# A change to a kernel

A Trainium2 kernel in raw Bass. Each change is traced through the code before it is run; then its result is given, and at the end why.

## The inputs

From the reference program:

~~~python
D_MODEL = 1024
BATCH = 1
SEQ = 256
DEPTH = 2
GRID_W = 64
CTX_LEN = 256
N_MIXERS = 2
N_A_LAYERS = (DEPTH + N_MIXERS - 1) // N_MIXERS
N_B_LAYERS = DEPTH // N_MIXERS
DN_ALPHA = (2.0 * DEPTH) ** 0.25
DN_BETA = (8.0 * DEPTH) ** -0.25
LN_EPS = 1e-5
CHUNK = 128
ROWS_PER_CHUNK = CHUNK // GRID_W
A_WIDTH = D_MODEL
A_HEADS = 8
A_GROUP = A_WIDTH // A_HEADS
GLA_HEADS = 4
GLA_DK = D_MODEL // 2 // GLA_HEADS
GLA_DV = D_MODEL // GLA_HEADS
GLA_QK = GLA_HEADS * GLA_DK
GLA_V = GLA_HEADS * GLA_DV
GLA_GATE_RANK = 16
GLA_TAU = 16.0
GLA_CHUNK = 64
GLA_IN = 2 * GLA_QK + 2 * GLA_V + 2 * GLA_GATE_RANK
PEER_HEADS = 8
PEER_NKEYS = 128
PEER_EXPERTS = PEER_NKEYS * PEER_NKEYS
PEER_QDIM = 128
PEER_HALF = PEER_QDIM // 2
PEER_TOPK = 16
PEER_BLOCK = 128
CHUNK_2 = 64
PE_DIM = 256
EPS = 1e-6
M_HEADS = 4
M_DK = 256
M_DV = 256
M_QK = M_HEADS * M_DK
M_V = M_HEADS * M_DV
CONV_K = 4
R_HEADS = 4
R_DK = 256
R_DV = 512
R_QK = R_HEADS * R_DK
R_V = R_HEADS * R_DV
def setup_inputs(seed=0):
    out = dict(first_inputs(seed))
    for name, value in second_inputs(seed + 1).items():
        if name != "x":
            out[name + "_2"] = value
    return out
def setup_inputs(seed=0):
    import zlib
    import numpy as np
    out = dict(_drawn_inputs(seed))
    spreads = {}
    factors = {'ctx': 3.191,
     'c_ctx': 4.461,
     'b_mod': 3.118,
     'a_norm_g': 8.0,
     'a_norm_b': 8.0,
     'a_b_s': 22.276,
     'b_w_gate': 2.992,
     'b_gate_bias': 8.0,
     'b_gn_g': 36.356,
     'conv_b_2': 8.0,
     'm_norm_g_2': 3.063,
     'r_norm_g_2': 2.778,
     'b_ff2_2': 3.299,
     'norm3_g_2': 14.737}
    for name, (base, spread) in spreads.items():
        noise = np.random.default_rng([zlib.crc32(name.encode()), seed]).standard_normal(out[name].shape)
        drawn = base * np.exp(spread * noise) if base else spread * noise
        out[name] = __import__('jax').numpy.asarray(drawn.astype(out[name].dtype))
    for name, factor in factors.items():
        out[name] = (out[name] * factor).astype(out[name].dtype)
    return out
~~~

## The kernel

This version passes the check below. Parts that the changes do not touch are left out, as marked.

~~~python
from collections import namedtuple
from math import prod
from contextlib import ExitStack, contextmanager
import numpy as np
import concourse.bass as bass
from concourse import mybir
F32 = mybir.dt.float32
F32R = mybir.dt.float32r
U32 = mybir.dt.uint32
I32 = mybir.dt.int32
ALU = mybir.AluOpType
ACT = mybir.ActivationFunctionType
AX_X = mybir.AxisListType.X
P = 128
D = 1024
DB = D // P
SEQ = 256
DEPTH = 2
# ... lines 19 to 21 left out
NC = 512
PAIR = 2
A_HEADS = 8
GLA_HEADS, GLA_DK, GLA_DV, GLA_RANK, GLA_TAU, GLA_CHUNK = 4, 128, 256, 16, 16.0, 64
GLA_QK = GLA_HEADS * GLA_DK
# ... lines 27 to 30 left out
SPREAD = 1.25
LAST_TILES = (1, 0)
AHEAD, MOD_SPREAD = -12, 3.5
# ... lines 34 to 39 stand in the diff
class Steps:
    def __init__(self, engine, sem):
        self.engine, self.sem, self.n = engine, sem, 0
# ... lines 43 to 58 left out
def matmul(k, out, lhsT, rhs, first, last):
    return k.nc.tensor.matmul(out, lhsT, rhs, start=first, stop=last)
# ... lines 61 to 92 left out
        def sem(name):
            made.append(ctx.enter_context(k.nc.semaphore(name)))
            return made[-1]
# ... lines 96 to 110 left out
        sem(n) for n in ("cond_landed", "acted_set", "b_mod_landed", "m_clear", "sums_clear", "mod_used", "mod_taken",
                         "mod_rows_stored")]
# ... lines 113 to 175 left out
def first_mix(k, sem, x, h, buf, given_landed, conditioned):
    H, K = PEER_HEADS, PEER_KEYS
    nc, given = k.nc, k.given
    V, S = nc.vector, nc.scalar
    LANDING, SPLITS = 4, 5
# ... lines 181 to 188 left out
        sem(n) for n in ("h_rows_landed", "v_rows_landed", "ws_landed", "n_rows_landed", "g_row_landed", "m_rows_landed",
                         "keys_landed", "keys_clear")]
    chunk_high, chunk_low, chunk_used = [sem(n) for n in ("mix_high", "mix_low", "mix_used")]
    h1_set, turned, turn_high, turn_low, acted, taken, q_taken = [
        sem(n) for n in ("h1_set", "mix_turned", "mix_turn_high", "mix_turn_low", "acted", "mix_taken", "q_taken")]
    spread_set, root_set, v_set, spatial_done, y_set, h2_set = [
        sem(n) for n in ("mix_spread", "mix_root", "v_set", "spatial_done", "mix_y_set", "h2_set")]
# ... lines 196 to 201 left out
    hold = buf.hold
    bs = hold(bs=[P, A_HEADS])
    stats, moments, spread, root, inverse = hold(stats=[P, 4, 2, 6], moments=[P, 4, 2], spread=[P, 4], root=[P, 4],
                                                 inverse=[P, 4])
    x_stats, x_moments, x_spread, x_root, x_inverse = hold(
        x_stats=[P, 4, 2, 6], x_moments=[P, 4, 2], x_spread=[P, 4], x_root=[P, 4], x_inverse=[P, 4])
# ... lines 208 to 256 left out
        for j, part in enumerate((4, 3)):
# ... lines 258 to 267 left out
    def pe_turns(pe, s):
        if s == 0:
# ... lines 270 to 272 left out
            for j in range(4):
                mm = matmul(k, k.psum[:, j, :], k.ones[32 * j:32 * j + 1, :], conditioned.m[32 * j:32 * j + 1, 0, :], True, True)
# ... lines 275 to 284 left out
        for n, (t, half, at) in enumerate(TURNS_Y):
            yield at
            pe.wait_ge(y_set, 4 * s + n + 1)
# ... lines 288 to 456 left out
    def dve_v_norm(dve, step, s):
# ... lines 458 to 466 left out
        V.tensor_scalar(spread[:, 0:2], moments[:, 0:2, 1], LN_EPS, None, ALU.add).then_inc(spread_set, 1)
# ... lines 468 to 479 left out
    def dve_gates(dve, s):
        for n, (t, half, at) in enumerate(SPATIAL):
# ... lines 482 to 488 left out
            last.then_inc(y_set, 1)
# ... lines 490 to 501 left out
    def dve_out(dve, step, s):
        for g in (4, 5):
            span = slice((g - 4) * NC, (g - 3) * NC)
            for t in range(2):
# ... lines 506 to 512 left out
                V.tensor_tensor(part, k.psum[:, bank_of(s, g, t), :], g_row[:, span], ALU.mult).then_inc(taken, 1)
# ... lines 514 to 565 left out
def second_mix(k, sem, x, h, buf, before, chosen):
    H, DV, QK, K = GLA_HEADS, GLA_DV, GLA_QK, PEER_KEYS
    nc, given = k.nc, k.given
    V, S = nc.vector, nc.scalar
# ... lines 570 to 574 left out
    LANDING = 3
# ... lines 576 to 587 left out
        sem(n) for n in ("masks_landed", "wg_landed", "w2_landed", "late_landed", "g1_landed",
                         "gla_keys_landed")]
    keys_clear, wg_clear, ones_set, unit_clear = [sem(n) for n in ("gla_keys_clear", "wg_clear", "ones_set", "unit_clear")]
    chunk_high, chunk_low, chunk_used, lat_taken, pass_done = [
        sem(n) for n in ("gla_high", "gla_low", "gla_used", "lat_taken", "gla_pass_done")]
    spread_set, root_set, h1_set, turned, turn_high, turn_low, act_taken, dve_taken = [
        sem(n) for n in ("gla_spread", "gla_root", "gla_h1_set", "gla_turned", "gla_turn_high", "gla_turn_low",
                         "gla_act_taken", "gla_dve_taken")]
    wg_high, wg_low, low_sums, low_set, z_done, z_set, abs_set, exp_set, log_set, g_set = [
        sem(n) for n in ("wg_high", "wg_low", "low_sums", "gates_low_set", "z_done", "z_set", "gla_abs_set", "gla_exp_set",
                         "gla_log_set", "g_set")]
    ctx_sums, ctx_exp, ctx_keys, state_sums, state_set, decay_sums, decay_set, far_set = [
        sem(n) for n in ("ctx_sums", "ctx_exp", "ctx_keys", "state_sums", "state_set", "decay_sums", "decay_set", "far_set")]
    unit_sums, unit_exp, unit_keys, unit_turned, q_copied, k_copied, unit_scores, att_set, updates, stepped, o_done, o_set = [
        sem(n) for n in ("unit_sums", "unit_exp", "unit_keys", "unit_turned", "q_copied", "k_copied", "unit_scores",
                         "att_set", "unit_updates", "stepped", "o_done", "o_set")]
    y_set, y_inverse_set, y_scaled, h2_set, q_rows_set, q_turned, q_taken, scored = [
        sem(n) for n in ("gla_y_set", "y_inverse_set", "y_scaled", "gla_h2_set", "q_rows_set", "q_turned", "gla_q_taken",
                         "gla_scored")]
# ... lines 607 to 616 left out
    hold = buf.hold
    member, gain, decay, chain = hold(member=[P, 2], gain=[P, DB], decay=[P, 4, H, 2], chain=[P, 4, H, 2])
    prefix, suffix, after_in, before_in = [masks[:, n, :] for n in range(4)]
    after, before_, every = [ctx_masks[:, n, :] for n in range(3)]
    stats, moments, spread, root, inverse = hold(stats=[P, 4, 2, 6], moments=[P, 4, 2], spread=[P, 4], root=[P, 4],
# ... lines 622 to 624 left out
    x_stats, x_moments, x_spread, x_root, x_inverse = hold(
# ... lines 626 to 639 left out
        of = PASSES[p][0]
# ... lines 641 to 668 left out
        for at, part, src, _ in LINES:
# ... lines 670 to 733 left out
        for j, bank in enumerate(banks):
# ... lines 735 to 741 left out
        for n, (at, part, _, _) in enumerate(LINES):
# ... lines 743 to 790 left out
    def pe_units(pe):
        for u, (d, t) in enumerate(UNITS):
# ... lines 793 to 813 left out
            for a in range(H):
                for c in range(2):
                    span = slice(a * P + c * GLA_CHUNK, a * P + (c + 1) * GLA_CHUNK)
# ... lines 817 to 850 left out
        of, t = PASSES[p]
        bank = p % 2
# ... lines 853 to 872 left out
        of, t = PASSES[QUERIES[i]]
# ... lines 874 to 967 left out
        of, t = PASSES[QUERIES[i]]
# ... lines 969 to 989 left out
        for j, bank in enumerate(banks):
            act.wait_ge(z_done, first + j + 1)
            S.copy(g[:, t % 2, j * QK:(j + 1) * QK], k.psum[:, bank, :]).then_inc(z_set, 1)
    def act_logs(act, e, first, count):
# ... lines 994 to 996 left out
        for n in range(count):
            act.wait_ge(exp_set, first + n + 1)
            S.activation(e[:, n, :], e[:, n, :], ACT.Ln, bias=k.ones[:, 0:1]).then_inc(log_set, 1)
    def act_spread(act):
        for n, (_, _, _, to) in enumerate(LINES):
# ... lines 1002 to 1089 left out
    def high(act, n):
# ... lines 1091 to 1101 left out
        if SLOT_OF[n] == 9:
            act.wait_ge(y_set, 2)
        if SLOT_OF[n] == 10:
            act.wait_ge(h2_set, 2)
        to = slots[SLOT_OF[n]].high
# ... lines 1107 to 1204 left out
        of, t = PASSES[QUERIES[i]]
# ... lines 1206 to 1240 left out
    def sums(dve, step, t):
# ... lines 1242 to 1263 left out
        V.tensor_scalar(spread[:, t:t + 1], moments[:, t, 1:2], LN_EPS, None, ALU.add).then_inc(spread_set, 1)
# ... lines 1265 to 1281 left out
        for n, bank in enumerate(banks):
# ... lines 1283 to 1358 left out
    def dve_units(dve, step):
# ... lines 1360 to 1363 left out
        for u, (d, t) in enumerate(UNITS):
# ... lines 1365 to 1386 left out
            for n in range(UPDATES[u][1] - UPDATES[u][0]):
# ... lines 1388 to 1391 left out
                for a in range(H):
                    of, span = k.psum[:, 6 + a // 2, a % 2 * DV:(a % 2 + 1) * DV], slice(a * DV, (a + 1) * DV)
# ... lines 1394 to 1411 left out
        to = slots[SLOT_OF[n]]
# ... lines 1413 to 1434 left out
    def vector(dve, step, first_pick):
# ... lines 1436 to 1447 left out
        def read_out(j):
# ... lines 1449 to 1462 left out
            last.then_inc(y_set, 1)
            dve.wait_ge(root_set, 5 + j)
            dve.wait_ge(y_set, j + 1)
            V.reciprocal(y_inverse[:, t, :], y_root[:, t, :]).then_inc(y_inverse_set, 1)
        def take(p):
            of, t = PASSES[p]
            span = slice((of - 3) * NC, (of - 2) * NC)
# ... lines 1470 to 1474 left out
            V.tensor_tensor(part, k.psum[:, p % 2, :], g1_row[:, span], ALU.mult).then_inc(dve_taken, 1)
# ... lines 1476 to 1556 left out
    def x_norm(step, t):
# ... lines 1558 to 1560 left out
        step.mark(V.scalar_tensor_tensor(x[:, t, :], x[:, t, :], x_inverse[:, t:t + 1], late[:, 3, :], ALU.mult, ALU.add))
# ... lines 1562 to 1583 left out
    H = PEER_HEADS
    G = len(tiles) * H
    V, S = k.nc.vector, k.nc.scalar
    e = Kit()
    iota_set, places_set, rows_used, dots_done, exp_asked, exp_done, shares_set, gelu_done, weighed, diag_set, summed = [
        chosen_sems(k, sem)[n] for n in ("iota_set", "places_set", "rows_used", "dots_done", "exp_asked", "exp_done",
                                         "shares_set", "gelu_done", "weighed", "diag_set", "summed")]
# ... lines 1591 to 1764 left out
Part = namedtuple("Part", "name blocks groups channels biased lag")
Chunk = namedtuple("Chunk", "part group pair last at")
PARTS = (Part("qk", 8, 4, True, False, 4), Part("vo", 8, 4, False, True, 4),
         Part("rqk", 8, 4, True, False, 4), Part("rv", 8, 4, False, True, 4),
         Part("rg", 8, 4, False, True, 4), Part("gates", 8, 4, False, True, 4),
         Part("bm", 8, 2, False, False, 4), Part("br", 16, 2, False, False, 3), Part("out", 8, 2, False, False, 3),
         Part("pw", 2, 2, False, False, 3), Part("ff1", 8, 8, True, False, 4), Part("ff2", 32, 2, False, False, 3), Part("pe", 8, 2, False, False, 3))
LANDING, SPLITS, BIAS_ROWS = 6, 4, 3
# ... lines 1773 to 1776 left out
    for part in PARTS:
# ... lines 1778 to 1783 left out
N_BIASED = sum(part.groups for part in PARTS if part.biased)
GROUP_OF = {(c.part.name, c.group): c.at for c in CHUNKS}
BIASED_OF = {at: n for n, at in enumerate(c.at for c in CHUNKS if c.part.biased and c.last)}
# ... lines 1787 to 1792 left out
IN_AT = 4 * D + 2 * HEADS
IN_STARTS = {"qk": 0, "vo": 2 * D, "rqk": IN_AT, "rv": IN_AT + 2 * D, "rg": IN_AT + 4 * D, "gates": IN_AT + 6 * D}
# ... lines 1795 to 1797 left out
    layer, c = n // N_CHUNKS, CHUNKS[n % N_CHUNKS]
    given, part = k.given, c.part
    if part.name in IN_STARTS:
# ... lines 1801 to 1812 left out
def second_block(k, x, out, ahead):
    H = HEADS
    nc, given = k.nc, k.given
    V, S = nc.vector, nc.scalar
    at = IN_AT
    END = DEPTH * N_CHUNKS
    with ExitStack() as ctx:
        def sem(name):
            return ctx.enter_context(nc.semaphore(name))
        chunk_landed = ahead.chunk_landed
        bias_landed = [sem(f"bias_landed{n}") for n in range(BIAS_ROWS)]
# ... lines 1824 to 1835 left out
        ff_biased = sem("ff_biased")
        gate_high, gate_split, gate_sums, abs_set, exp_set, more_set, log_set, m_set, least_set, gate_turned, gate_cols_set = [
# ... lines 1838 to 1845 stand in the diff
        merged_set, f_high_set, f_set, pt_high_set, pt_set, out_set, out_stored = [
            sem(n) for n in ("merged_set", "f_high_set", "f_set", "pt_high_set", "pt_set", "out_set", "out_stored")]
        def hold(**shapes):
            return ctx.enter_context(buffers(k, **shapes))
# ... lines 1850 to 1853 left out
        first = dict(
            gap=[P, SPLITS * PAIR * NC], weights_low=(pair, F32R), hT_high=(turned_rows, F32R), hT_low=(turned_rows, F32R),
            warm=[P, 1], bias_rows=[P, BIAS_ROWS, NC], wide_row=[P, D], decay=[P, H, 3 * P], cos=[P, SEQ], sin=[P, SEQ],
            wgs_high=(gates_in, F32R), wgs_low=(gates_in, F32R),
            r_weight=[P, 2, 3 * P], stats=[P, 8, 2, 6], moments=[P, 8, 2], spread=[P, 8], root=[P, 8], inverse=[P, 8],
            x_stats=[P, 2, 2, 6], x_moments=[P, 2, 2], x_spread=[P, 2], x_root=[P, 2], x_inverse=[P, 2],
            gate_cols=[P, 16], den=[P, H, 2], den_inverse=[P, H, 2], inverse_diag=[P, 2, P], inverse_row=[P, SEQ])
        taken = sum(-(-prod((shape[0] if isinstance(shape, tuple) else shape)[1:]) // 16) * 16 for shape in first.values())
        shared = [dict(gap=[P, taken], **plan) for plan in (
            dict(yrT_low=([P, 16, SEQ], F32R)),
            dict(a1=[P, 2, SEQ], a2=[P, 2, SEQ], logs=[P, 2, 3 * P], weight=[P, 2, 3 * P]),
            dict(pw=[P, 2, D], relu=[P, 2, 4 * SEQ]), dict(rg=[P, H, 2, NC]))]
        assert taken + 4 * D <= LEAD
        weights_high = ahead.weights_high
        ((_, weights_low, hT_high, hT_low, warm, bias_rows, wide_row, decay, cos, sin, wgs_high, wgs_low,
          r_weight, stats, moments, spread, root, inverse, x_stats, x_moments, x_spread, x_root, x_inverse, gate_cols, den,
          den_inverse, inverse_diag, inverse_row), (_, yrT_low), (_, a1, a2, logs, weight), (_, pw, relu), (_, rg), _) = share(
            first, *shared, dict(lead=[P, LEAD]))
        weights, hT, wgs = Split(weights_high, weights_low), Split(hT_high, hT_low), Split(wgs_high, wgs_low)
        hold(landing=[P, LANDING, PAIR, NC], cols=[P, DEPTH, N_COLS], wg=[P, DEPTH, DB, 2 * H])
        pick_row, past = hold(pick_row=[P, H, P], past=[P, SEQ])
        with split_buffers(k, "f", [P, D_FF // P, SEQ]) as f:
            pass
        rraw, yrT_high, raw = share(dict(rraw=[P, 16, SEQ]), dict(yrT_high=([P, 16, SEQ], F32R)),
# ... lines 1878 to 1884 stand in the diff
        ymT, yrT, pTs = Split(ymT_high, ymT_low), Split(yrT_high, yrT_low), Split(pT_high, pT_low)
        y = x[:, 2:4, :]
        square = x[:, 2, :]
# ... lines 1888 to 1893 stand in the diff
            n = layer * N_GROUPS + GROUP_OF[name, group]
            engine.wait_ge(emptied[n % 2], n // 2 + 1)
# ... lines 1896 to 1898 left out
        def _(sp):
            for n in range(END):
# ... lines 1901 to 1910 left out
                if c.part.biased and c.last:
                    biased = layer * N_BIASED + BIASED_OF[c.at]
                    if biased >= BIAS_ROWS:
                        before = [m for m in BIASED_OF if BIASED_OF[m] == (biased - BIAS_ROWS) % N_BIASED][0] \
                            + (biased - BIAS_ROWS) // N_BIASED * N_GROUPS
                        sp.wait_ge(emptied[before % 2], before // 2 + 1)
                    first = {"vo": 2 * D, "rv": at + 2 * D, "rg": at + 4 * D, "gates": at + 6 * D}[c.part.name] + g * NC
                    sp.dma_start(bias_rows[:, biased % BIAS_ROWS, :],
                                 given["b_in_2"][layer][first:first + NC].partition_broadcast(P))\
                      .then_inc(bias_landed[biased % BIAS_ROWS], 16)
# ... lines 1921 to 1933 left out
        def token_products(bank, lhs, w, c, tiles=range(2)):
            for t in tiles:
                for b in range(PAIR):
                    mm = split_matmul(k, k.psum[:, bank + t, :],
                                      lhs.part(slice(None), c.pair * PAIR + b, slice(t * P, (t + 1) * P)),
                                      w.part(slice(None), b), c.pair == 0 and b == 0, c.last and b == PAIR - 1)
            return mm
        def channel_products(bank, rhs, w, c):
            for m in range(4):
                to = k.psum[:, bank + m // 2, m % 2 * SEQ:(m % 2 + 1) * SEQ]
                for b in range(PAIR):
                    mine, tokens = w.part(slice(None), b, slice(m * P, (m + 1) * P)), rhs.part(slice(None), c.pair * PAIR + b)
# ... lines 1946 to 1958 left out
        def pe_inverse_row(pe, n):
            pe.wait_ge(inverse_diag_set, n + 1)
            for t in range(2):
                mm = matmul(k, k.psum[:, 5, t * P:(t + 1) * P], k.ones[:, :], inverse_diag[:, t, :], True, True)
            mm.then_inc(inverse_sums, 1)
        def pe_gates(pe):
            for layer in range(DEPTH):
# ... lines 1966 to 1969 left out
                for b in range(DB):
                    mm = split_matmul(k, k.psum[0:GATE_ROWS, 4, 0:SEQ], wgs.part(slice(None), layer, b), hT.part(slice(None), b),
# ... lines 1972 to 1981 left out
        def causal_blocks(w):
            return (0, w[:, 0:P], 0, True), (1, w[:, P:SEQ], 0, False), (1, w[:, SEQ:3 * P], 1, True)
        def causal_scores(bank, x_blocks, a):
            for s, (to, queries) in enumerate(((slice(0, SEQ), slice(0, SEQ)), (slice(SEQ, 3 * P), slice(P, SEQ)))):
# ... lines 1986 to 1989 left out
        def pe_heads(pe):
            for layer in range(DEPTH):
                for a in range(H + 1):
                    yield layer * N_CHUNKS + 30 + 6 * a
                    if a == 0:
                        pe.wait_ge(gate_cols_set, layer + 1)
                        pe.wait_ge(more_landed, 80)
# ... lines 1997 to 2007 stand in the diff
                        pe.wait_ge(conv_acted, layer * 4 + (2 if a < 2 else 4))
                        if a >= 2:
                            pe.wait_ge(y_set, layer * H + a - 1)
                        causal_scores(bank, qk, a)
                        matmul(k, k.psum[:, bank + 1, 0:SEQ], pick_row[0:H, a, :], rows[0:H, 3, P:], True, True)\
                            .then_inc(head_scores, 1)
# ... lines 2014 to 2020 left out
        def pe_retention(pe):
            for layer in range(DEPTH):
                for a in range(H + 1):
# ... lines 2024 to 2026 left out
                    if a >= 1:
# ... lines 2028 to 2030 left out
                        wait_taken(pe, layer, "rv", a - 1)
                        for t, part, s, last in causal_blocks(r_weight[:, (a - 1) % 2, :]):
                            mm = matmul(k, k.psum[:, 6 + t, :], part, rv[:, s, (a - 1) * R_DV:a * R_DV], s == 0, last)
# ... lines 2034 to 2037 left out
        def pe_turns_r(pe):
            for layer in range(DEPTH):
                for pair in range(8):
# ... lines 2041 to 2047 left out
                    turn_pair(rv, pair)
# ... lines 2049 to 2087 left out
        def _(pe):
            asides = [Aside(work(pe)) for work in (pe_tail, pe_gates, pe_heads, pe_turns_m, pe_retention, pe_turns_r)]
            for n in range(END):
# ... lines 2091 to 2103 left out
                if n == END - 1:
                    w = weights.part(slice(None), n % SPLITS)
# ... lines 2106 to 2109 left out
                products(bank_of(layer, c), LHS.get(c.part.name, hT), weights.part(slice(None), n % SPLITS), c)\
# ... lines 2111 to 2124 left out
        def act_inverse_diag(act, n):
            act.wait_ge(x_inverse_set, n + 1)
            for t in range(2):
                last = S.activation(inverse_diag[:, t, :], k.ident[:, :], ACT.Copy, scale=x_inverse[:, t:t + 1])
# ... lines 2129 to 2156 left out
        def act_gates(act):
            for layer in range(DEPTH):
# ... lines 2159 to 2176 stand in the diff
                    a = (slot - 34) // 6
                    if a < H:
                        yield layer * N_CHUNKS + slot
                        act.wait_ge(logs_set, layer * H + a + 1)
                        S.activation(logs[:, a % 2, 0:SEQ], logs[:, a % 2, 0:SEQ], ACT.Exp, bias=gate_cols[:, a:a + 1])
                        S.activation(logs[:, a % 2, SEQ:], logs[:, a % 2, SEQ:], ACT.Exp, bias=gate_cols[:, H + a:H + a + 1])\
                            .then_inc(probs_set, 1)
                    if a >= 1:
                        bank = 4 + 2 * ((a - 1) % 2)
# ... lines 2186 to 2192 stand in the diff
                act_root(act, layer * N_ROOTS + ROOTS["ym"], root[:, :], spread[:, :])
                yield layer * N_CHUNKS + 66
                act.wait_ge(m_inverse, layer + 1)
                act.wait_ge(m_rows_set, layer + 1)
                for i in range(8):
                    mine = y[:, i % 2, i // 2 * M_DV:(i // 2 + 1) * M_DV]
# ... lines 2199 to 2203 left out
        def act_retention(act):
            for layer in range(DEPTH):
                base = layer * N_CHUNKS
                for a in range(H):
                    yield base + 77 + 4 * a
                    act.wait_ge(r_sums, layer * H + a + 1)
                    for t in range(2):
                        last = S.copy(rv[:, t, a * R_DV:(a + 1) * R_DV], k.psum[:, 6 + t, :])
                    last.then_inc(r_set, 1)
                    if a % 2 == 1:
                        half = slice(2 * a - 2, 2 * a + 2)
# ... lines 2215 to 2219 left out
                        for i in range(2 * a - 2, 2 * a + 2):
                            mine = rv[:, i % 2, i // 2 * R_DV:(i // 2 + 1) * R_DV]
# ... lines 2222 to 2228 left out
        def act_tail(act):
            for layer in range(DEPTH):
# ... lines 2231 to 2246 left out
                S.activation(warm[:, :], k.ones[:, 0:1], ACT.Sqrt)
# ... lines 2248 to 2275 left out
            for t in range(2):
                act.wait_ge(half_set, t + 1)
                act.wait_ge(x_inverse_set, DEPTH * 3 + t + 1)
                S.activation(y[:, t, 0:NC], y[:, t, 0:NC], ACT.Copy, scale=x_inverse[:, t:t + 1]).then_inc(half_out_set, 1)
# ... lines 2280 to 2289 left out
        def act_take(act, layer, c):
# ... lines 2291 to 2296 left out
            if name == "pe":
                act.wait_ge(x_inverse_set, layer * 3 + 3)
                for t in range(2):
                    if layer == DEPTH - 1 and c.group == 1:
                        act.wait_ge(last_sums, t + 1)
                    last = S.activation(y[:, t, c.group * NC:(c.group + 1) * NC], k.psum[:, bank + t, :], ACT.Sigmoid,
                                        scale=x_inverse[:, t:t + 1])
# ... lines 2304 to 2307 left out
                if c.group == 1:
                    S.activation(warm[:, :], k.ones[:, 0:1], ACT.Sqrt)
# ... lines 2310 to 2343 left out
        def dve_x_inverse(dve, step, n):
# ... lines 2345 to 2353 left out
            V.reciprocal(x_inverse[:, :], x_root[:, :]).then_inc(x_inverse_set, 1)
# ... lines 2355 to 2361 left out
        def dve_tail(dve, step):
# ... lines 2363 to 2420 left out
            for t in range(2):
                mine = slice(NC, D)
# ... lines 2423 to 2435 left out
            for t in range(2):
                dve.wait_ge(root_set, DEPTH * N_ROOTS + t + 1)
                V.reciprocal(x_inverse[:, t:t + 1], x_root[:, t:t + 1]).then_inc(x_inverse_set, 1)
                dve.wait_ge(x_inverse_set, DEPTH * 3 + t + 1)
                V.scalar_tensor_tensor(y[:, t, NC:], x[:, t, NC:], x_inverse[:, t:t + 1], wide_row[:, NC:], ALU.mult, ALU.mult)\
                    .then_inc(out_set, 1)
        def dve_rows(dve, step):
            def shifted(of, by):
                return rows[0:H, of, P - by:P + SEQ - by]
            for layer in range(DEPTH):
# ... lines 2446 to 2451 stand in the diff
                    given = wg[:, :, :, :].rearrange("p l b n -> p (l b) n")
                    V.tensor_tensor(low[:, :, 0:32].rearrange("p m (r n) -> p m r n", n=2 * H),
# ... lines 2454 to 2461 left out
                f_rows = slice(32, 32 + H)
# ... lines 2463 to 2493 left out
                    step.mark(V.scalar_tensor_tensor(rows[0:H, to, P:], rows[0:H, of, P:], 0.0 if i == 7 else LOWEST,
                                                     shifted(of, 1 << i), ALU.max, ALU.max))
                step.settle()
                V.tensor_tensor(li[0:H, :], rows[0:H, 0, P:], rows[0:H, 3, P:], ALU.add).then_inc(m_set, 1)
                yield base + 26
                dve.wait_ge(gate_turned, layer + 1)
                V.tensor_copy(gate_cols[:, :], k.psum[:, 5, 0:4 * H]).then_inc(gate_cols_set, 1)
        def dve_conv(dve, step):
            for layer in range(DEPTH):
                for i in range(4):
# ... lines 2504 to 2521 left out
        def dve_heads(dve, step):
            for layer in range(DEPTH):
                for a in range(H + 1):
# ... lines 2525 to 2531 stand in the diff
                        step.settle()
                        step.mark(V.scalar_tensor_tensor(den[:, of, :], den[:, of, :], -1.0, den[:, of, :], ALU.mult, ALU.max))
# ... lines 2534 to 2537 left out
                        V.reciprocal(den_inverse[:, of, :], den[:, of, :]).then_inc(den_set, 1)
                    if a < H:
                        bank, mine = 4 + 2 * (a % 2), logs[:, a % 2, :]
                        yield base
                        dve.wait_ge(head_scores, layer * H + a + 1)
                        V.scalar_tensor_tensor(mine[:, 0:SEQ], k.psum[:, bank + 1, 0:SEQ], -1.0, past[:, :], ALU.mult, ALU.add)
                        V.scalar_tensor_tensor(mine[:, SEQ:], k.psum[:, bank + 1, P:SEQ], -1.0, past[:, 0:P], ALU.mult, ALU.add)\
                            .then_inc(logs_set, 1)
                        yield base + 2
                        dve.wait_ge(probs_set, layer * H + a + 1)
                        V.scalar_tensor_tensor(weight[:, a % 2, :], k.psum[:, bank, 0:3 * P], DK ** -0.5, mine, ALU.mult, ALU.mult)\
                            .then_inc(head_weighed, 1)
                    if a >= 1:
                        yield base + 2
                        dve.wait_ge(y_set, layer * H + of + 1)
                        for t in range(2):
                            step.mark(V.bn_stats(stats[:, 2 * of + t, 0, :], y[:, t, of * M_DV:(of + 1) * M_DV]))
                yield layer * N_CHUNKS + 60
                step.settle()
                for i in range(8):
                    step.mark(V.bn_aggr(moments[:, i, :], stats[:, i, 0:1, :]))
                step.settle()
                V.tensor_scalar(spread[:, :], moments[:, :, 1], RMS_EPS, None, ALU.add).then_inc(spread_set, 1)
# ... lines 2561 to 2563 left out
                dve.wait_ge(gated, layer * 10 + 2)
                for t in range(2):
                    for a in range(H):
# ... lines 2567 to 2573 stand in the diff
                    yield layer * N_CHUNKS + 69 + pair
                    dve_splits(dve, layer, TURNS["ym"], (pair,), ymT, "m")
        def dve_rope(dve, step):
# ... lines 2577 to 2616 left out
        def dve_r_stats(dve, step, layer, a):
            dve.wait_ge(r_set, layer * H + a + 1)
            for t in range(2):
                step.mark(V.bn_stats(stats[:, 2 * a + t, 0, :], rv[:, t, a * R_DV:(a + 1) * R_DV]))
        def dve_r_norm(dve, step, layer, half):
            base = layer * N_CHUNKS + 83 + 8 * half
            mine = slice(4 * half, 4 * half + 4)
            yield base
            step.settle()
            for i in range(4 * half, 4 * half + 4):
                step.mark(V.bn_aggr(moments[:, i, :], stats[:, i, 0:1, :]))
            step.settle()
            V.tensor_scalar(spread[:, mine], moments[:, mine, 1], RMS_EPS, None, ALU.add).then_inc(spread_set, 1)
# ... lines 2630 to 2632 left out
            dve.wait_ge(gated, layer * 10 + 2 + 2 * half + 2)
            for a in (2 * half, 2 * half + 1):
                yield base + 1 + a % 2
                for t in range(2):
                    mine = rv[:, t, a * R_DV:(a + 1) * R_DV]
                    last = V.scalar_tensor_tensor(mine, mine, moments[:, 2 * a + t, 0:1], rg[:, a, t, :], ALU.subtract, ALU.mult)
# ... lines 2639 to 2644 left out
        def dve_take(dve, step, layer, c):
            bank, name, g = bank_of(layer, c), c.part.name, c.group
            n = layer * N_GROUPS + c.at
            span = slice(g * NC, (g + 1) * NC)
# ... lines 2649 to 2662 left out
            if c.part.biased:
                biased = layer * N_BIASED + BIASED_OF[c.at]
# ... lines 2665 to 2688 stand in the diff
                    last = V.tensor_tensor(x[:, t, span], x[:, t, span], k.psum[:, bank + t, :], ALU.add)
                last.then_inc(emptied[n % 2], 1)
# ... lines 2691 to 2693 left out
            if name == "pe":
                dve.wait_ge(emptied[n % 2], n // 2 + 1)
                wait_taken(dve, layer, "pw", 1)
                for t in range(2):
                    step.mark(V.tensor_tensor(y[:, t, span], y[:, t, span], pw[:, t, span], ALU.mult))
                step.settle()
                for t in range(2):
                    last = V.tensor_tensor(x[:, t, span], x[:, t, span], y[:, t, span], ALU.add)
# ... lines 2702 to 2721 left out
def first_block(k, x, h, ahead):
    TK, K, H = PEER_TOPK, PEER_KEYS, PEER_HEADS
    nc, given = k.nc, k.given
    V, S = nc.vector, nc.scalar
    def gap(units):
        return [P, int(units * D)]
    with cleared(k) as (ctx, sem):
# ... lines 2729 to 2743 left out
        gates = dict(gap=gap(34), e=[P, 2, NC], wg=[P, DB, 64], w2=[P, GLA_QK], wg_high=([P, DB, 64], F32R),
# ... lines 2745 to 2765 left out
        ((_, m0.landing, m0.m, m0.cond, m0.acted), of_mix1, (_, hT_high, hT_low), of_experts0, of_latent, of_gates, (_, m2.low),
         of_units, (_, m2.lat_rows, m2.ctx_rows, m2.n_rows), (_, m2.late, m2.g1_row), of_context, (_, m2.scores, _, m2.q_rows),
         (_, high6, low6, _, high7, low7, _, high8, low8, _, high9, low9, high10, low10), (_, m4.diag, tail_rows), _) = \
            ctx.enter_context(
                overlay(k, mod, mix1, mix1_turned, experts0, latent, gates, gates_low, units, rows, late, context, scored,
# ... lines 2771 to 2789 left out
        def hold(**shapes):
            return ctx.enter_context(buffers(k, **shapes))
        m1.hold = m2.hold = hold
# ... lines 2793 to 2809 left out
        def pe_tail_rows(pe):
            for n, (at, part, _) in enumerate(TAIL_LINES):
# ... lines 2812 to 2816 left out
                for b in range(2):
                    mm = matmul(k, k.psum[:, b, :], k.ones[at:at + 1, :], tail_rows[at:at + 1, part, b * NC:(b + 1) * NC], True, True)
# ... lines 2819 to 2824 left out
        stats, moments, spread, root, inverse = mixed1.small
        block = ctx.enter_context(nc.Block())
        def tail_sums(dve, step, n):
# ... lines 2828 to 2843 left out
            step.mark(V.bn_aggr(moments[:, t, :], stats[:, t, :, :]))
            step.settle()
            V.tensor_scalar(spread[:, t:t + 1], moments[:, t, 1:2], LN_EPS, None, ALU.add).then_inc(tail_spread, 1)
# ... lines 2847 to 2850 left out
        def tail_norm(dve, step, n):
            t = LAST_TILES[n]
            step.mark(V.scalar_tensor_tensor(x[:, t, :], x[:, t, :], moments[:, t, 0:1], tail_rows[:, 1, :], ALU.subtract, ALU.mult))
# ... lines 2854 to 2912 left out
        def _(act):
# ... lines 2914 to 2916 left out
            for to, name in ((k.ident, "ident"), (k.ones, "ones")):
# ... lines 2918 to 2955 left out
def program(nc, given, out):
    with ExitStack() as ctx:
        k = Kit()
        k.nc, k.given, k.made = nc, given, 0
        def sem(name):
            return ctx.enter_context(nc.semaphore(name))
        k.row_landed = [sem(f"row_landed{n}") for n in range(ROW_RING)]
        k.rows_gathered, k.tiles_summed, k.chosen = 0, 0, {}
        k.psum = ctx.enter_context(nc.psum_tensor("psum", [P, 8, NC], F32))
        k.modulation = nc.dram_tensor("modulation", (2, DEPTH * 6 * D), F32).ap()
        with buffers(k, ident=[P, P], ones=[P, P], x=[P, 4, D]) as (k.ident, k.ones, x):
# ... lines 2967 to 2971 left out
            with buffers(k, lead=[P, LEAD], landing=[P, LANDING, PAIR, NC], cols=[P, DEPTH, N_COLS],
                         wg=[P, DEPTH, DB, 2 * HEADS]) as (_, ahead.landing, ahead.cols, ahead.wg):
# ... lines 2974 to 3008 left out
def kernel(**inputs):
# ... lines 3010 to 3018 left out
    gates = np.zeros((DEPTH, P, 2), np.float32)
# ... lines 3020 to 3023 left out
        gates], axis=2)
# ... lines 3025 to 3038 left out
~~~

## The check

Each version is built for the chip and then run in the instruction-level simulator with its race detector on. The run must end, and the outputs must be finite and agree with the reference within bounds. A version can fail by a data race, a semaphore race, a deadlock, NaN or inf, wrong values, a read of memory that it has not written, or a refusal by the build. The simulator fills memory that was never written with NaN and refuses most reads of bytes that still belong to an earlier tile. The race detector takes semaphore waits and drains, with what follows from them, as order. Queue order serves between TensorE's matmuls and transposes, except in the row-tile case below; on another engine it does not order a compute instruction's write after an earlier compute instruction's read, whatever the distance. It also counts as data races, when nothing orders them, two engines on one PSUM bank and 32-partition quadrant, reads included; two matmuls from different row tiles of one tiling mode into one bank and quadrant; and two Pool instructions in which different Q7 cores both read or both write the same 16 partitions, the cores being counted from each operand's start partition. A wait on an engine's compute instruction covers its earlier compute instructions. Most reads of SBUF or PSUM bytes last written under another tensor's name are refused, padding included.

## Change 1, to the kernel above

~~~diff
--- before.py
+++ after.py
@@ -34,6 +34,7 @@
 LOWEST = -3.0e38
 MASKED = -1.0e30
 HEADS, DK, M_DV, R_DV, CONV_K = 4, 256, 256, 512, 4
+V_STEP, V_ONES = 272, 2
 D_FF = 4 * D
 class Kit:
     pass
@@ -1838,8 +1839,8 @@
             sem(n) for n in ("gate_high", "gate_split", "gate_sums", "abs_set", "exp_set", "more_set", "log_set", "m_set", "least_set",
                              "gate_turned", "gate_cols_set")]
         convolved, conv_acted, roped, gated = [sem(n) for n in ("convolved", "conv_acted", "roped", "gated")]
-        head_scores, logs_set, probs_set, head_weighed, head_sums, den_set, y_set = [
-            sem(n) for n in ("head_scores", "logs_set", "probs_set", "head_weighed", "head_sums", "den_set", "y_set")]
+        v_ones_set, head_scores, logs_set, probs_set, head_weighed, head_sums, den_set, y_set = [
+            sem(n) for n in ("v_ones_set", "head_scores", "logs_set", "probs_set", "head_weighed", "head_sums", "den_set", "y_set")]
         r_scores, r_weighed, r_sums, r_set = [sem(n) for n in ("r_scores", "r_weighed", "r_sums", "r_set")]
         m_inverse, m_rows_set, m_scaled, r_inverse, r_rows_set, r_scaled = [
             sem(n) for n in ("m_inverse", "m_rows_set", "m_scaled", "r_inverse", "r_rows_set", "r_scaled")]
@@ -1878,7 +1879,7 @@
                                     dict(raw=[P, 16, SEQ + CONV_K - 1]))
         (ymT_high, ymT_low), qk = share(dict(ymT_high=([P, DB, SEQ], F32R), ymT_low=([P, DB, SEQ], F32R)),
                                         dict(qk=[P, 16, SEQ]))
-        vo = hold(vo=[P, 2, 2 * D])
+        vo = hold(vo=[P, 2, HEADS * V_STEP + D])
         (rows, li, fg, spare), (pT, pT_high, pT_low), rv = share(
             dict(rows=[P, 4, P + SEQ], li=[P, SEQ], fg=[P, SEQ], spare=[P, SEQ]), dict(pT=[P, 2, SEQ], pT_high=([P, 2, SEQ], F32R), pT_low=([P, 2, SEQ], F32R)),
             dict(rv=[P, 2, 2 * D]))
@@ -1888,6 +1889,12 @@
         block = ctx.enter_context(nc.Block())
         def columns_of(part, group):
             return COLUMNS[group] if part.name in ("qk", "rqk") else group
+        def heads_of(part):
+            return part.rearrange("p (a n) -> p a n", n=M_DV)
+        def vo_part(t, g):
+            if g < 2:
+                return vo[:, t, 0:H * V_STEP].rearrange("p (a n) -> p a n", n=V_STEP)[:, 2 * g:2 * g + 2, 0:M_DV]
+            return heads_of(vo[:, t, H * V_STEP + (g - 2) * NC:H * V_STEP + (g - 1) * NC])
         def bank_of(layer, c):
             return 2 * ((layer * N_GROUPS + c.at) % 2)
         def wait_taken(engine, layer, name, group):
@@ -1997,11 +2004,11 @@
                     if a >= 1:
                         bank, w = 4 + 2 * ((a - 1) % 2), weight[:, (a - 1) % 2, :]
                         pe.wait_ge(head_weighed, layer * H + a)
+                        if layer == 0 and a == 1:
+                            pe.wait_ge(v_ones_set, 2)
                         for t, part, s, last in causal_blocks(w):
-                            matmul(k, k.psum[:, bank, t * M_DV:(t + 1) * M_DV], part, vo[:, s, (a - 1) * M_DV:a * M_DV],
-                                   s == 0, last)
-                        for t, part, s, last in causal_blocks(w):
-                            mm = matmul(k, k.psum[:, bank + 1, SEQ + 2 * t:SEQ + 2 * t + 2], part, k.ones[:, 0:2], s == 0, last)
+                            mm = matmul(k, k.psum[:, bank + t, 0:M_DV + V_ONES], part,
+                                        vo[:, s, (a - 1) * V_STEP:(a - 1) * V_STEP + M_DV + V_ONES], s == 0, last)
                         mm.then_inc(head_sums, 1)
                     if a < H:
                         bank = 4 + 2 * (a % 2)
@@ -2159,18 +2166,20 @@
                 base = layer * N_CHUNKS
                 for g in (2, 3):
                     yield base + 25 + 4 * g
-                    mine = vo[:, :, g * NC:(g + 1) * NC]
                     wait_taken(act, layer, "vo", g)
-                    S.activation(mine, mine, ACT.Sigmoid).then_inc(gated, 1)
+                    for t in range(2):
+                        last = S.activation(vo_part(t, g), vo_part(t, g), ACT.Sigmoid)
+                    last.then_inc(gated, 1)
                 for g in range(H):
                     yield base + 73 + 4 * g
                     wait_taken(act, layer, "rg", g)
                     S.activation(rg[:, g, :, :], rg[:, g, :, :], ACT.Silu).then_inc(gated, 1)
                 for g in range(4):
                     yield base + 89 + 4 * g
-                    mine = vo[:, :, g * NC:(g + 1) * NC]
                     wait_taken(act, layer, "gates", g)
-                    S.activation(mine, mine, ACT.Sigmoid).then_inc(gated, 1)
+                    for t in range(2):
+                        last = S.activation(vo_part(t, g), vo_part(t, g), ACT.Sigmoid)
+                    last.then_inc(gated, 1)
         def act_heads(act):
             for layer in range(DEPTH):
                 for slot in range(34, 59, 6):
@@ -2186,7 +2195,7 @@
                         yield layer * N_CHUNKS + slot
                         act.wait_ge(den_set, layer * H + a)
                         for t in range(2):
-                            last = S.activation(y[:, t, (a - 1) * M_DV:a * M_DV], k.psum[:, bank, t * M_DV:(t + 1) * M_DV],
+                            last = S.activation(y[:, t, (a - 1) * M_DV:a * M_DV], k.psum[:, bank + t, 0:M_DV],
                                                 ACT.Copy, scale=den_inverse[:, a - 1, t:t + 1])
                         last.then_inc(y_set, 1)
                 yield layer * N_CHUNKS + 61
@@ -2446,6 +2455,9 @@
                 base = layer * N_CHUNKS
                 if layer == 0:
                     yield base
+                    for t in range(2):
+                        V.memset(vo[:, t, 0:H * V_STEP].rearrange("p (a n) -> p a n", n=V_STEP)[:, :, M_DV:M_DV + V_ONES], 1.0)\
+                            .then_inc(v_ones_set, 1)
                     dve.wait_ge(gate_high, 1)
                     low = wgs.low[:, :, :, :].rearrange("p l b n -> p (l b) n")
                     high = wgs.high[:, :, :, :].bitcast(F32).rearrange("p l b n -> p (l b) n")
@@ -2525,7 +2537,7 @@
                     base = layer * N_CHUNKS + 33 + 6 * a
                     if a >= 1:
                         of = a - 1
-                        sums = k.psum[:, 5 + 2 * (of % 2), SEQ:SEQ + 4].rearrange("p (t n) -> p t n", t=2)[:, :, 0]
+                        sums = k.psum[:, 4 + 2 * (of % 2):6 + 2 * (of % 2), M_DV]
                         yield base
                         dve.wait_ge(head_sums, layer * H + of + 1)
                         step.mark(V.tensor_copy(den[:, of, :], sums))
@@ -2567,7 +2579,7 @@
                         if a % 2 == 0:
                             yield layer * N_CHUNKS + 63 + t
                         mine = y[:, t, a * M_DV:(a + 1) * M_DV]
-                        last = V.scalar_tensor_tensor(mine, mine, moments[:, 2 * a + t, 0:1], vo[:, t, D + a * M_DV:D + (a + 1) * M_DV],
+                        last = V.scalar_tensor_tensor(mine, mine, moments[:, 2 * a + t, 0:1], vo_part(t, 2 + a // 2)[:, a % 2, :],
                                                       ALU.subtract, ALU.mult)
                 last.then_inc(m_rows_set, 1)
                 for pair in range(4):
@@ -2665,24 +2677,23 @@
                 dve.wait_ge(x_inverse_set, layer * 3 + 1)
                 dve.wait_ge(bias_landed[biased % BIAS_ROWS], 16 * (biased // BIAS_ROWS + 1))
                 for t in range(2):
-                    to = {"vo": vo[:, t, span], "gates": vo[:, t, span], "rv": rv[:, t, span], "rg": rg[:, g, t, :]}[name]
-                    last = V.scalar_tensor_tensor(to, k.psum[:, bank + t, :], x_inverse[:, t:t + 1],
-                                                  bias_rows[:, biased % BIAS_ROWS, :], ALU.mult, ALU.add)
+                    to = {"vo": vo_part(t, g), "gates": vo_part(t, g), "rv": heads_of(rv[:, t, span]), "rg": heads_of(rg[:, g, t, :])}[name]
+                    last = V.scalar_tensor_tensor(to, heads_of(k.psum[:, bank + t, :]), x_inverse[:, t:t + 1],
+                                                  heads_of(bias_rows[:, biased % BIAS_ROWS, :]), ALU.mult, ALU.add)
                 last.then_inc(emptied[n % 2], 1)
             if name == "bm":
                 dve.wait_ge(gated, layer * 10 + 6 + g + 1)
                 for t in range(2):
-                    last = V.tensor_tensor(y[:, t, span], k.psum[:, bank + t, :], vo[:, t, span], ALU.mult)
+                    last = V.tensor_tensor(heads_of(y[:, t, span]), heads_of(k.psum[:, bank + t, :]), vo_part(t, g), ALU.mult)
                 last.then_inc(emptied[n % 2], 1)
             if name == "br":
-                gate = slice(D + g * NC, D + (g + 1) * NC)
                 dve.wait_ge(gated, layer * 10 + 8 + g + 1)
                 for t in range(2):
-                    last = V.tensor_tensor(vo[:, t, gate], k.psum[:, bank + t, :], vo[:, t, gate], ALU.mult)
+                    last = V.tensor_tensor(vo_part(t, 2 + g), heads_of(k.psum[:, bank + t, :]), vo_part(t, 2 + g), ALU.mult)
                 last.then_inc(emptied[n % 2], 1)
                 dve.wait_ge(emptied[n % 2], n // 2 + 1)
                 for t in range(2):
-                    last = V.tensor_tensor(y[:, t, span], y[:, t, span], vo[:, t, gate], ALU.add)
+                    last = V.tensor_tensor(heads_of(y[:, t, span]), heads_of(y[:, t, span]), vo_part(t, 2 + g), ALU.add)
                 last.then_inc(merged_set, 1)
             if name in ("out", "ff2"):
                 for t in range(2):
~~~

### Trace

1. Hunks in diff order.
 - Constants `V_STEP, V_ONES = 272, 2`.
 - New semaphore `v_ones_set`.
 - `vo` goes from `[P, 2, 2 * D]` to `[P, 2, HEADS * V_STEP + D]`, 2048 to 2112 floats per t.
 - Helpers `heads_of` and `vo_part`.
 - `pe_heads`: a wait on `v_ones_set`; one matmul set of 258 columns into `bank + t` replaces two sets.
 - `act_gates`: sigmoids per t through `vo_part`.
 - `act_heads`: reads `bank + t`, 0:256.
 - `dve_rows`: two memsets of ones, at layer 0 only.
 - `dve_heads`: `sums` from two banks, column 256; the gate operand goes through `vo_part`.
 - `dve_take`: "vo", "gates", "rv", "rg", "bm" and "br" use 3-D views.

2. Index check of `vo_part`. For g=0 it gives heads 0 and 1, at 0:256 and 272:528. For g=1 it gives 544:800 and 816:1072. For g=2 the slice is 1088:1600 and for g=3 1600:2112, which ends at the row's end. Every view is `[P, 2, 256]`. `heads_of` on a 512-wide slice of `k.psum`, `bias_rows`, `rv`, `rg` or `y` has the same shape. The dictionary in `dve_take` evaluates all entries for g 0 to 3, and all are in range. The operands of each instruction therefore agree.

3. Matmul sequence. `causal_blocks(w)` yields (0, s=0, last), (1, s=0, not last), (1, s=1, last). Bank `bank` gets one starting and stopping matmul; `bank + 1` gets a start and then an accumulate. The right-hand side for head a-1 is `(a-1)*272` to `+258`, at most 816:1074, inside 1088. An output of 258 fp32 is 1032 bytes, inside one 2 KiB bank. Each bank has its own group, so `first_mm` in one cannot clear the other's bits. Numerically, column 256 is the weights summed against ones, as before.

4. Does the new write of `bank + 1` 0:258 trample scores still in use? Head a-1's row in `bank + 1` 0:SEQ is read by the two DVE ops ending in `logs_set`. `head_weighed` is a later DVE instruction, and PE waits for `head_weighed` at layer*4 + a. A wait covers that engine's earlier instructions, so those reads are finished.

5. ACT now reads `bank + 1` too. The next head writing that pair is a+1: its scores wait `y_set` at `layer * H + a - 1` with a increased by two, which is the evacuation of this very head. For a=2 the wait is layer*4+1, head 0. DVE reads `sums` in both banks after `head_sums`, then raises `den_set`, and ACT reads only after `den_set`; these two do not meet in a bank. For heads 2 and 3, DVE itself waits `y_set` through `layer * H + of + 1` before its statistics, so any PE wait on a later DVE increment (`emptied`, `r_weighed`) also covers ACT's reads. The retention score banks are left out. Nothing printed leaves bank 5 or 7 open.

6. `sums = k.psum[:, 4 + 2*(of%2):6 + 2*(of%2), M_DV]` is `[P, 2]` with a 512-element step. For of=1 the banks are 6:8, in range. It is one PSUM input of a DVE copy into SBUF `den`, and it is legal.

7. `act_gates`: two activations per group with the increment on the second. `gated` still rises once per group, ten per layer, so waits such as `layer * 10 + 6 + g + 1` still match. `br` reads and writes `vo_part(t, 2 + g)`, and the following add waits `emptied`. These are the same waits as in the old code.

8. Ones at layer 0. `V.memset(...[:, :, M_DV:M_DV + V_ONES], 1.0)` writes columns 256:258 of four heads for t=0 and 1; `v_ones_set` reaches 2 before PE at layer 0, a=1. The takes for "vo" and "gates" write only 0:M_DV of each head, so within `vo` nothing touches these columns. Does anything under another name touch them between layer 0 and layer 1?

9. Allocation near `vo`. `with split_buffers(k, "f", [P, D_FF // P, SEQ]) as f: pass` takes space for `f` and gives it back. Next come `share(rraw / yrT_high / raw)`, `share(ymT / qk)`, `hold(vo)` and the `rows / pT / rv` share. Those are laid over the bytes released by `f`. Offsets from `f`'s start, in bytes per partition:
 - `f`: 32*256*4 = 32768 for each of high and low, 65536 together. `ff2` is a token product whose left side is taken by `.part`, and `f_high_set` and `f_set` name the two halves.
 - First share: 16*259*4 = 16576, so 0 to 16576.
 - `ymT` or `qk`: 16384, to 32960.
 - `vo`: 2*2112*4 = 16896, 32960 to 49856.
 - Last share: 16384, to 66240.
 The old sum was 65728, just enough to cover 65536, which fits deliberate overlaying. `vo` therefore lies wholly inside the second half of `f`, 32768 to 65536.

10. Run the overlay through the layers. In layer 0, "ff1" has eight groups of four blocks, 32 blocks of 256 columns, and fills both halves of `f` completely. The ones of head 0, t=0 sit at 32960 + 1024 = 33984, inside block 1 of the second half; the ones of head 3, t=1 sit at 32960 + 8448 + 4288 = 45696, also inside. All sixteen ones columns are overwritten with parts of feed-forward activations. The old code took its ones from `k.ones`, outside this region, and every byte of `vo` it read was rewritten by each layer's takes.

11. Layer 1. `dve_rows` guards the memsets with `if layer == 0:`, so none is issued again. "vo" takes restore only 0:256 of each head. At layer 1, a=1, PE waits `head_weighed` at 5; the `v_ones_set` wait is skipped and would be met anyway. The matmul then streams `vo[:, 0, 0:258]`, whose columns 256:258 were last written under the name of `f`. Such a read is refused. On the chip it would give wrong denominators.

12. Could the offset estimate be wrong enough to spare `vo`? The body of `split_buffers` is left out. A second half elsewhere would contradict the single release by the `with`. If the halves are swapped in order, `vo` still lies in one of them. The growth of 512 bytes only moves the last share; the full total cannot be formed from the printed lines, though printed pieces leave room.

13. Weighing. The new views, banks and counts hold. The ones columns are initialised once, yet share bytes with `f`, which layer 0 fills on every schedule. The forecast is a refused read at layer 1's first value matmul; wrong values would be its consequence only if the read were allowed.

Verdict before the run: it reads memory that it has not written, or goes out of bounds (chance of passing: 6 in 100).

### Result

The version read memory that it had not written, or went out of bounds.

~~~text
RuntimeError: Attempt to read data for sbuf tensor vo_233 (id: 238) accessed memory that's potentially conflicting with
  - f_low_226 (line 58, 
~~~

## Trying a fix

Steps 10 and 11 found it: `vo_233` is read where `f_low_226` was written last. The message is cut after "line 58, ". The repair must rewrite the ones in every layer, after `f` is spent; the "vo" take already has that place.

~~~diff
--- before.py
+++ after.py
@@ -2005,6 +2005,6 @@
                         bank, w = 4 + 2 * ((a - 1) % 2), weight[:, (a - 1) % 2, :]
                         pe.wait_ge(head_weighed, layer * H + a)
-                        if layer == 0 and a == 1:
-                            pe.wait_ge(v_ones_set, 2)
+                        if a == 1:
+                            pe.wait_ge(v_ones_set, 4 * (layer + 1))
                         for t, part, s, last in causal_blocks(w):
                             mm = matmul(k, k.psum[:, bank + t, 0:M_DV + V_ONES], part,
@@ -2456,7 +2456,4 @@
                 if layer == 0:
                     yield base
-                    for t in range(2):
-                        V.memset(vo[:, t, 0:H * V_STEP].rearrange("p (a n) -> p a n", n=V_STEP)[:, :, M_DV:M_DV + V_ONES], 1.0)\
-                            .then_inc(v_ones_set, 1)
                     dve.wait_ge(gate_high, 1)
                     low = wgs.low[:, :, :, :].rearrange("p l b n -> p (l b) n")
@@ -2678,4 +2675,7 @@
                 dve.wait_ge(bias_landed[biased % BIAS_ROWS], 16 * (biased // BIAS_ROWS + 1))
                 for t in range(2):
+                    if name == "vo" and g < 2:
+                        V.memset(vo[:, t, 0:H * V_STEP].rearrange("p (a n) -> p a n", n=V_STEP)[:, 2 * g:2 * g + 2, M_DV:M_DV + V_ONES], 1.0)\
+                            .then_inc(v_ones_set, 1)
                     to = {"vo": vo_part(t, g), "gates": vo_part(t, g), "rv": heads_of(rv[:, t, span]), "rg": heads_of(rg[:, g, t, :])}[name]
                     last = V.scalar_tensor_tensor(to, heads_of(k.psum[:, bank + t, :]), x_inverse[:, t:t + 1],
~~~

Each layer now writes the ones beside the value columns, two groups times two tiles, four increments per layer, and PE waits for 4 and then 8. The overlay with `f` is ordered as for the value columns. Groups 0 and 1 of "vo" end at chunks 19 and 23, before head 1 at slot 36, so the wait should not block. The remaining risk is a left-out use of the old `vo` layout or a second fault that the refusal hid. Chance of passing: 87 in 100.

The patched version passed the check.

The run confirms that ones rewritten in each layer's "vo" takes remove the refusal, and that waits for 4 and 8 are met. It does not show that the wait on `v_ones_set` is needed apart from `head_weighed`. The chunk numbers 19 and 23 assume the left-out loop keeps the order of `PARTS`. The patch cures the fault, at the price of four small memsets per layer; the patched version was not run on a chip.

## Why change 1 failed

The deciding rule is the check's: most reads of SBUF or PSUM bytes last written under another tensor's name are refused, and the read of `vo` here is one of them. That the refused read is the first value matmul of layer 1 is likely, since the message names only tensors.

Before the change the ones came from `k.ones`, and the takes rewrote every byte of `vo` that was read. By the code a chip would be harmed too: column 256 would sum weights against feed-forward residue and give a wrong `den` in layer 1.

The trace in hindsight. The forecast was right, and by the real cause. Step 8 asked the question, and steps 9 to 11 decided it. The order of the halves and the body of `split_buffers` were left out, as step 12 said; the message now names the low half, which confirms the overlap. In step 5 the phrase "with a increased by two" is a slip: counted from the loop turn that sums head a-1, `a` rises by one, so the scores of head a+1 wait for `layer * H + a`, as the step's own example shows; its conclusion stands. Step 5 also leaned on unprinted retention lines for banks 5 and 7; the pass of the patched version, with the same matmuls and reads, settles that for the check only.

To carry over. When a constant column is placed inside a buffer that shares bytes with a later tensor, and the loop's other writes skip that column, check that it is written again after each use of the sharing tensor and before the next read of the column.
